# RWKV, feed-forward, forgetting-attention and mixture-of-experts trunk with final norm

A Trainium2 kernel in Tile, and a series of changes to it. Each change is traced through the code, then its result is given.

The kernel keeps 256 tokens of 1024 features in two `res` tiles and adds the output of four blocks to them: RWKV, a feed-forward block, attention with a forget gate, and a mixture of eight experts. A `Weights` object streams weight tiles into rotating `raw` slots and splits each into a high and a low part, and three matmuls per product (`mm3`, `mm3s`) restore precision. Every PSUM tile has the tag `ps`, which has eight slots of one bank each. The experts run in an unrolled loop over the first 128 tokens of each, and a conditional loop serves the rest when `top` exceeds 127. The scheduler orders engines and DMAs from the tiles' reads and writes and gives a slot back after the last access to its tile.

## The inputs

The reference program's inputs, by name, type and shape:

~~~text
x: float32 [1, 256, 1024]
norm_g: float32 [2, 2, 1024]
final_g: float32 [1024]
rwkv_mu: float32 [1, 6, 1024]
rwkv_w_rkv: float32 [1, 3, 1024, 1024]
rwkv_w0: float32 [1, 1024]
rwkv_w1: float32 [1, 1024, 64]
rwkv_w2: float32 [1, 64, 1024]
rwkv_a0: float32 [1, 1024]
rwkv_a1: float32 [1, 1024, 64]
rwkv_a2: float32 [1, 64, 1024]
rwkv_g1: float32 [1, 1024, 128]
rwkv_g2: float32 [1, 128, 1024]
rwkv_k_k: float32 [1, 1024]
rwkv_k_a: float32 [1, 1024]
rwkv_r_k: float32 [1, 16, 64]
rwkv_gn_g: float32 [1, 1024]
rwkv_gn_b: float32 [1, 1024]
rwkv_w_o: float32 [1, 1024, 1024]
fox_w_in: float32 [1, 1024, 4112]
fox_b_f: float32 [1, 16]
fox_q_gain: float32 [1, 64]
fox_k_gain: float32 [1, 64]
fox_w_o: float32 [1, 1024, 1024]
ffn_w_gu: float32 [1, 1024, 7168]
ffn_w_down: float32 [1, 3584, 1024]
moe_w_router: float32 [1, 1024, 8]
moe_w_gu: float32 [1, 8, 1024, 7168]
moe_w_down: float32 [1, 8, 3584, 1024]
~~~

## The kernel

This version passes the check below. Parts that the changes do not touch are left out, as marked.

~~~python
import math
from contextlib import ExitStack
import numpy as np
import concourse.bass as bass
import concourse.tile as tile
from concourse import mybir
from concourse._compat import with_exitstack
F32 = mybir.dt.float32
F32R = mybir.dt.float32r
I32 = mybir.dt.int32
AF = mybir.ActivationFunctionType
ALU = mybir.AluOpType
AX = mybir.AxisListType
PSUM = bass.MemoryType.PSUM
DRAM = bass.MemoryType.DRAM
D = 1024
T = 256
H = 16
HD = 64
F = 3584
E = 8
KB = D // 128
FB = F // 128
NU = 45
OPT = dict(
    whole='rv',
    sb=2,
    nu=45,
    q1='sync',
    q2='sync',
    q3='sync',
    q4='sync',
    t0=19.0,
    slack=0.0,
# ... lines 35 to 42 left out
    order='m11 xr b10 b01 o00 c11 s1 m00 m01 m10 v01 c01 s0 o01 f01 xv v00 o11 o10 ev '
          'b00 b11 c10 f00 f10 c00 xk h f11 L v11 g1 D1 D0 O g0 w F hg d '
          'v10 ')
NRA = 3
NRB = 4
NWH = 4
NWL = 3
N_EARLY = 62
AHEAD = 200
GN_EPS = 64e-5
RMS_EPS = 1e-6
DECAY_C = math.exp(-0.5)
_C = {}
_off = 0
for _n, _w in (("ident", 128), ("tri_in", 128), ("tri_ex", 128), ("gmask", 128), ("cind", 2), ("odd16", 1),
               ("tri_full", 256), ("amask", 256), ("tri_strict", 128), ("ones", 128), ("iota", 128), ("half", 128), ("tie", 64)):
    _C[_n] = (_off, _off + _w)
    _off += _w
CW = _off
C_RWKV = (0, _C["odd16"][1])
C_FOX = (_C["tri_full"][0], _C["amask"][1])
C_MOE = (_C["tri_strict"][0], CW)
# ... lines 65 to 69 left out
    def put(n, a):
        c[:, _C[n][0]:_C[n][1]] = a
# ... lines 72 to 88 left out
def bcast_rows(ap1d, n, off, parts=128):
    return bass.AP(tensor=ap1d.tensor, offset=ap1d.offset + off, ap=[[0, parts], [1, n]])
@with_exitstack
def tile_trunk(ctx: ExitStack, tc: tile.TileContext, x, norm_g, final_g, mu, w_rkv, w0, w1, w2, a0, a1, a2,
# ... lines 93 to 95 left out
    cpool = ctx.enter_context(tc.tile_pool(name="cpool", bufs=1))
    spool = ctx.enter_context(tc.tile_pool(name="spool", bufs=2))
    psum = ctx.enter_context(tc.tile_pool(name="psum", bufs=8, space=PSUM))
    dpool = ctx.enter_context(tc.tile_pool(name="dpool", bufs=1, space=DRAM))
    def ps(name="ps"):
        return psum.tile([128, 512], F32, name=name, tag="ps")
    res = [cpool.tile([128, D], F32, name=f"res{t}") for t in range(2)]
    nc.sync.dma_start(res[0], x[0, 0:128, :])
    ctile = {}
    def load_consts(pool, rng):
        t = pool.tile([128, rng[1] - rng[0]], F32, name=f"C{rng[0]}")
        nc.scalar.dma_start(t, cst[:, rng[0]:rng[1]])
        ctile[rng] = t
    def cc(n, lo=0, hi=None, parts=slice(0, 128)):
        a, b = _C[n]
        for rng, t in ctile.items():
# ... lines 112 to 117 left out
    epsr = cpool.tile([128, 1], F32, name="epsr")
    nc.gpsimd.memset(epsr, GN_EPS)
    epsq = cpool.tile([128, 1], F32, name="epsq")
    nc.gpsimd.memset(epsq, RMS_EPS)
    NV = 12
    vstack = ExitStack()
    vstack.enter_context(tc.using_default_side("right"))
    vrow = vstack.enter_context(tc.tile_pool(name="vrowp", bufs=1)).tile([NV, D], F32, name="vrow")
# ... lines 126 to 129 left out
    vt = cpool.tile([128, KB, NV], F32, name="vt")
# ... lines 131 to 135 left out
    def vcol(row, k):
        return vt[:, k, row:row + 1]
    kpn = lambda w: w.rearrange("(k p) n -> p k n", p=128)
    class Weights:
# ... lines 140 to 144 left out
        def load(self):
            while self.free and self.nd < len(self.specs):
                src, (a, w) = self.specs[self.nd]
                pool = self.free.pop(0)
                t = pool.tile([128, a, w], F32, name="raw", tag="raw")
                (nc.gpsimd if self.nd >= N_EARLY and self.nd % 2 else nc.sync).dma_start(t, src)
                self.raw.append((t, pool))
                self.nd += 1
        def more(self, pool, n, once=False):
            if once:
                self.once = pool
            self.free += [pool] * n
            self.load()
        def split_ahead(self):
            self.load()
            while self.nsp < min(self.ng + self.la, len(self.specs)):
                self.split_next()
        def split_next(self):
            t, pool = self.raw.pop(0)
            hl = [sp.tile(list(t.shape), F32R, name=nm, tag=nm) for sp, nm in zip(self.sp, ("wh", "wl"))]
# ... lines 165 to 170 left out
        def get(self):
            self.load()
            while self.nsp < min(self.ng + 1 + self.la, len(self.specs)):
                self.split_next()
            self.ng += 1
            return self.out.pop(0)
    def split(src, hi, lo):
        nc.scalar.copy(hi, src)
        nc.vector.tensor_tensor(lo, src, hi.bitcast(F32), ALU.subtract)
    def mm3(o, lh, ll, rh, rl, first, last):
        nc.tensor.matmul(o, lh, rh, start=first, stop=False)
        nc.tensor.matmul(o, lh, rl, start=False, stop=False)
        nc.tensor.matmul(o, ll, rh, start=False, stop=last)
    def mm3s(o, wh, wl, xh, xl, first, last):
        nc.tensor.matmul(o, wh, xh, start=first, stop=False)
        nc.tensor.matmul(o, wh, xl, start=False, stop=False)
        nc.tensor.matmul(o, wl, xh, start=False, stop=last)
    def rms_stats(t):
        ss = spool.tile([128, 2], F32, name="ss", tag="ss", bufs=4)
        for i in range(2):
            nc.scalar.activation(ps("junk"), res[t][:, i * 512:(i + 1) * 512], AF.Square, accum_out=ss[:, i:i + 1])
        rs = spool.tile([128, 1], F32, name="rs", tag="rs", bufs=4)
        nc.vector.tensor_scalar(rs, ss[:, 1:2], 1.0 / D, RMS_EPS, ALU.mult, ALU.add)
        nc.scalar.activation(rs, ss[:, 0:1], AF.Sqrt, bias=rs, scale=1.0 / D)
        nc.vector.reciprocal(rs, rs)
        return rs
    def rms_T(uT, grow, t):
        n = KB // len(uT)
        rs = rms_stats(t)
        for hf in range(2):
            xn = spool.tile([128, 512], F32, name="xn", tag="xn")
            nc.scalar.activation(xn, res[t][:, hf * 512:(hf + 1) * 512], AF.Copy, scale=rs)
            p = ps("ptr")
            for j in range(4):
                nc.tensor.transpose(p[:, j * 128:(j + 1) * 128], xn[:, j * 128:(j + 1) * 128], ident)
            for i in range(4 // n):
                k = hf * 4 + i * n
                nc.vector.tensor_tensor(
                    uT[k // n][:, :, t * 128:(t + 1) * 128],
                    p[:, i * n * 128:(i + 1) * n * 128].rearrange("p (j t) -> p j t", t=128),
                    vt[:, k:k + n, grow:grow + 1].to_broadcast([128, n, 128]), ALU.mult)
    class Norm:
        def __init__(self, grow, u32, uh=None, ul=None):
            self.grow, self.u32, self.uh, self.ul = grow, u32, uh, ul
            self.rs, self.ss, self.late = [None] * 2, {}, []
        def stat(self, t, hf):
            if hf == 0 and t not in self.ss:
                self.ss[t] = spool.tile([128, 2], F32, name="ss", tag="ss", bufs=4)
            nc.scalar.activation(ps("junk"), res[t][:, hf * 512:(hf + 1) * 512], AF.Square,
                                 accum_out=self.ss[t][:, hf:hf + 1])
        def scale(self, t):
            if self.rs[t] is None:
                self.rs[t] = spool.tile([128, 1], F32, name="rs", tag="rs", bufs=4)
            rs, ss = self.rs[t], self.ss[t]
            nc.vector.tensor_scalar(rs, ss[:, 1:2], 1.0 / D, RMS_EPS, ALU.mult, ALU.add)
            nc.scalar.activation(rs, ss[:, 0:1], AF.Sqrt, bias=rs, scale=1.0 / D)
            nc.vector.reciprocal(rs, rs)
        def rows(self, t, hf):
            ts = slice(t * 128, (t + 1) * 128)
            p = ps("ptr")
            for j in range(4):
                k = hf * 4 + j
                nc.tensor.transpose(p[:, j * 128:(j + 1) * 128], res[t][:, k * 128:(k + 1) * 128], ident)
            u = self.u32[hf][:, :, ts]
            nc.vector.tensor_tensor(u, p.rearrange("p (j t) -> p j t", t=128),
                                    vt[:, hf * 4:hf * 4 + 4, self.grow:self.grow + 1].to_broadcast([128, 4, 128]),
                                    ALU.mult)
            if self.uh is not None:
                split(u, self.uh[hf][:, :, ts], self.ul[hf][:, :, ts])
        def added(self, t, hf):
            self.flush()
            self.late.append((t, hf))
        def flush(self):
            for t, hf in self.late:
                with tc.high_priority(offset=AHEAD):
                    self.rows(t, hf)
                    self.stat(t, hf)
                    if hf == 1:
                        self.scale(t)
            self.late = []
        def all(self):
            for t in range(2):
                for hf in range(2):
                    self.added(t, hf)
            self.flush()
        def across(self, pool):
# ... lines 257 to 260 left out
            rsb = pool.tile([128, T], F32, name="rsb")
            nc.vector.tensor_copy(rsb, p[:, 0:T])
            return rsb
    def norm_tiles(pool):
        return [[pool.tile([128, 4, T], F32 if n == "u32" else F32R, name=f"{n}{i}", tag=f"{n}{i}") for i in range(2)]
                for n in ("u32", "uh", "ul")]
    def add_res(t, nh, p):
        cs = slice(nh * 512, (nh + 1) * 512)
        with tc.high_priority(offset=AHEAD):
            nc.vector.tensor_tensor(res[t][:, cs], res[t][:, cs], p, ALU.add)
    def out_proj_part(pw, W, k0, a, lhs, norm=None):
        ws = [W.get() for _ in range(2)]
        for t in range(2):
# ... lines 274 to 280 left out
    def sq_specs(w, a, n0=0, nhs=2):
        return [(kpn(w)[:, i * a:(i + 1) * a, n0 + nh * 512:n0 + (nh + 1) * 512], (a, 512))
                for nh in range(nhs) for i in range(KB // a)]
    def op_specs(w, a):
        return [(kpn(w)[:, i * a:(i + 1) * a, nh * 512:(nh + 1) * 512], (a, 512))
                for i in range(KB // a) for nh in range(2)]
# ... lines 287 to 303 left out
    CH = [(0, 1024), (1024, 1024), (2048, 1024), (3072, 512)]
# ... lines 305 to 313 left out
    def rwkv():
        es = ExitStack()
        qpool = es.enter_context(tc.tile_pool(name="rq", bufs=8))
        xpool = es.enter_context(tc.tile_pool(name="rx", bufs=2))
        mpool = es.enter_context(tc.tile_pool(name="rm", bufs=2))
        wsp = es.enter_context(tc.tile_pool(name="rws", bufs=OPT["sb"]))
        upool = es.enter_context(tc.tile_pool(name="ru", bufs=OPT["nu"]))
        lpool = es.enter_context(tc.tile_pool(name="rl", bufs=2))
        wraw = es.enter_context(tc.tile_pool(name="rwr", bufs=4))
        U2 = lambda shape, name, dt=F32: upool.tile(shape, dt, name=name, tag="u")
# ... lines 324 to 330 left out
        def mark(*key):
            done[key] = now[0]
        def free(n, kind):
            stock[kind].extend([now[0]] * n)
        def last(n, *key):
            calls[key] = calls.get(key, 0) + 1
            return calls[key] == n
# ... lines 338 to 408 left out
        hw = lpool.tile([65, T], F32, name="hw", bufs=1)
        ha = lpool.tile([65, T], F32, name="ha", bufs=1)
        hg = lpool.tile([128, T], F32, name="hg", bufs=1)
        nc.gpsimd.memset(hw[64:65, :], 1.0)
        nc.gpsimd.memset(ha[64:65, :], 1.0)
        def lora_w(parts, name):
            w = qpool.tile([128, KB, 128], F32, name=name, tag="Q")
            wm = qpool.tile([128, KB, 128], F32, name=name + "m", tag="Q")
# ... lines 417 to 464 left out
        def mixed(key, n):
# ... lines 466 to 470 left out
            for i in range(4):
                yield "W", ("d", i)
                if i % pair == 0:
                    yield "Q" if key == "k" else "U", 1 if whole else 2
                    tiles = [pool.tile([128, 2 * pair, T], F32 if whole else F32R, name=f"x{key}{nm}",
# ... lines 476 to 502 left out
        def wload(i):
            raw[i] = wraw.tile([128, 2, 512], F32, name="raw", tag="raw")
            nc.sync.dma_start(raw[i], specs[i][0])
# ... lines 506 to 512 left out
        def weights():
            ns = []
            for i, key in enumerate(wkey):
# ... lines 516 to 525 left out
                hi, lo = (wsp.tile([128, 2, 512], F32R, name=nm, tag=nm) for nm in ("wh", "wl"))
# ... lines 527 to 591 left out
        def decay_w(nh):
# ... lines 593 to 605 left out
            PC[nh] = lpool.tile([64, 8, 4], F32, name="PC", tag="PC")
            Mab[nh] = mpool.tile([64, 4, 8, 64], F32, name="Mab")
            nhc[nh] = w2s, a2s, kkb, kab, rkb
            mark("dw", nh)
        def operands(nh, t):
# ... lines 611 to 647 left out
            rn = lpool.tile([128, 8], F32, name="rn")
# ... lines 649 to 681 left out
            for par in range(2):
                Q[nh, t, par] = qpool.tile([128, 4, 2, 128], F32, name="Q", tag="Q")
# ... lines 684 to 696 left out
            bsum[nh, t] = lpool.tile([128, 8], F32, name="bs", tag=f"bs{nh}{t}", bufs=1)
# ... lines 698 to 712 left out
        BKT = {}
# ... lines 714 to 753 left out
        def solve(nh):
# ... lines 755 to 758 left out
            dU, dW = (dpool.tile([2, 32, 32, 32], F32, name=f"{n}{nh}") for n in ("dU", "dW"))
# ... lines 760 to 764 left out
            U = xpool.tile([128, 32, 32], F32, name="U", tag="x4")
            W = U2([128, 16, 32], "W")
# ... lines 767 to 774 left out
            for s in range(1, 31):
                n, w = (s + 1) // 2, 31 - s
                yield "V", 0.25 + 2 * n * w / 960
                tm = lpool.tile([128, 128], F32, name="tm", tag="tm", bufs=2)
# ... lines 779 to 790 left out
            w22 = xpool.tile([32, 32, 32], F32, name="w22", tag="x4")
# ... lines 792 to 823 left out
        def chain(nh, par):
            g3 = lambda a: h3(a)[:, par:8:2, :]
            yield "W", ("v", nh)
            for c in range(4):
# ... lines 828 to 844 left out
                if c < 3:
                    yield "G", cost_g(256), "i"
                    sp = lpool.tile([64, 4, 64], F32, name="sp", tag="sp", bufs=3)
                    nc.gpsimd.tensor_tensor(sp, g3(v)[0:64], PCb, ALU.mult)
                yield "A", cost_a(256)
                rh = lpool.tile([64, 256], F32, name="rh", tag="rh", bufs=3)
# ... lines 851 to 858 left out
                if c < 3:
# ... lines 860 to 866 left out
                    tmp = lpool.tile([64, 4, 64], F32, name="st", tag="st", bufs=2)
# ... lines 868 to 878 left out
                if last(2, "chain", nh, c):
                    free(3, "U")
        def gates(nh):
            yield "W", OPT["gateg"]
            yield "U", 4
# ... lines 884 to 902 left out
        def finish(nh, t):
            yield "W", ("chain", nh, 0, 2 * t + 1), ("chain", nh, 1, 2 * t + 1), ("gate", nh), ("bonus", nh, t)
            y = yt[nh, t]
            yield "U", 4
            st = lpool.tile([128, 16], F32, name="gst", tag="gst", bufs=3)
            mean, rstd = st[:, 0:8], st[:, 8:16]
            yield "V", 2 * cost_v(512) + 0.07
            nc.vector.tensor_reduce(mean, h3(y), AX.X, ALU.add)
            nc.vector.tensor_scalar(mean, mean, 1.0 / HD, None, ALU.mult)
            nc.vector.tensor_tensor(h3(y), h3(y), mean[:, :, None].to_broadcast([128, 8, HD]), ALU.subtract)
            yield "A", cost_a(512)
            sq = U2([128, 512], "ysq")
            nc.scalar.activation(sq, y, AF.Square)
            yield "V", cost_v(512), "i"
            nc.vector.tensor_tensor(y, y, gnb[nh], ALU.mult)
            yield "V", cost_v(512)
            nc.vector.tensor_reduce(rstd, h3(sq), AX.X, ALU.add)
            yield "A", 0.2, "q"
            nc.scalar.activation(rstd, rstd, AF.Sqrt, bias=epsr[:, 0:1], scale=1.0 / HD)
            yield "V", 0.07 + 2 * cost_v(512)
            nc.vector.reciprocal(rstd, rstd)
            nc.vector.tensor_tensor(h3(y), h3(y), rstd[:, :, None].to_broadcast([128, 8, HD]), ALU.mult)
            nc.vector.tensor_tensor(y, y, vsb[nh, t], ALU.add)
            yield "B", 1
            yield "P", 0.44
            p = ps("pz")
            ts = slice(t * 128, (t + 1) * 128)
            for j in range(4):
                nc.tensor.transpose(p[:, j * 128:(j + 1) * 128], y[:, j * 128:(j + 1) * 128], ident)
            yield "V", 0.85
            z = U2([128, 4, 128], "z")
            for j in range(4):
                nc.vector.scalar_tensor_tensor(z[:, j, :], p[:, j * 128:(j + 1) * 128], vcol(10, nh * 4 + j),
                                               gT[nh, j // 2][:, j % 2, ts], ALU.add, ALU.mult)
            free(1, "B")
            zh[nh, t] = U2([128, 4, 128], f"zh{nh}{t}", F32R)
            zl[nh, t] = U2([128, 4, 128], f"zl{nh}{t}", F32R)
            yield "A", cost_a(512)
            nc.scalar.copy(zh[nh, t], z)
            yield "V", cost_v(512)
            nc.vector.tensor_tensor(zl[nh, t], z, zh[nh, t].bitcast(F32), ALU.subtract)
            free(6 if last(2, "fin", nh) else 4, "U")
            mark("fin", nh, t)
# ... lines 946 to 984 left out
    def ffn(W, npool, next_norm):
        es = ExitStack()
        pool = es.enter_context(tc.tile_pool(name="ff", bufs=1, reuse_waits="tile"))
# ... lines 988 to 991 left out
        rot = es.enter_context(tc.tile_pool(name="ffr", bufs=2, reuse_waits="tile"))
        hh = [pool.tile([128, 4, T], F32R, name=f"hh{c}") for c in range(7)]
        hl = [pool.tile([128, 4, T], F32R, name=f"hl{c}") for c in range(7)]
        late = []
        for c in range(7):
# ... lines 997 to 1009 left out
            for t in range(2):
                sg = spool.tile([128, 512], F32, name="sg", tag="xn")
                nc.scalar.activation(sg, pgu[0][t], AF.Silu, scale=norm.rs[t])
                hm = rot.tile([128, 512], F32, name="hm")
# ... lines 1014 to 1023 left out
        for cs_ in [[c] for c in range(12)] + [[12, 13]]:
            ws = {c: W.get() for c in cs_}
            for t in range(2):
                ts = slice(t * 128, (t + 1) * 128)
                for nh in range(2):
                    ns = slice(nh * 512, (nh + 1) * 512)
                    for c in cs_:
                        for k in range(2):
# ... lines 1032 to 1041 left out
        es.close()
        return norm2
    def fox(W, npool, norm, norm2):
        es = ExitStack()
        pool = es.enter_context(tc.tile_pool(name="fx", bufs=1, reuse_waits="tile"))
        rot = es.enter_context(tc.tile_pool(name="fxr", bufs=2, reuse_waits="tile"))
        load_consts(pool, C_FOX)
        wf = pool.tile([128, KB, H], F32, name="wf")
        nc.gpsimd.dma_start(wf, kpn(f_w_in[0])[:, :, 4 * D:4 * D + H])
        bfb = pool.tile([128, H], F32, name="bfb")
        nc.gpsimd.dma_start(bfb, bcast_rows(f_bf, H, 0))
        gains = pool.tile([64, 2], F32, name="gains")
        nc.gpsimd.dma_start(gains[:, 0:1], f_qg.rearrange("o d -> d o"))
        nc.gpsimd.dma_start(gains[:, 1:2], f_kg.rearrange("o d -> d o"))
        nc.gpsimd.tensor_scalar(gains[:, 0:1], gains[:, 0:1], HD ** -0.5, None, ALU.mult)
        u32, uh, ul = norm.u32, norm.uh, norm.ul
        rs = norm.rs
        qT = pool.tile([65, H, T], F32, name="qT")
        kT = pool.tile([65, H, T], F32, name="kT")
        nc.gpsimd.memset(qT[64:65], 1.0)
        lf = pool.tile([128, 2, H], F32, name="lf")
        def forget():
            for t in range(2):
                p = ps("pf")
                for k in range(KB):
                    i, j = divmod(k, 4)
                    nc.tensor.matmul(p[:, 0:H], u32[i][:, j, t * 128:(t + 1) * 128], wf[:, k, :],
                                     start=(k == 0), stop=(k == KB - 1))
                z = rot.tile([128, H], F32, name="fz")
                nc.vector.scalar_tensor_tensor(z, p[:, 0:H], rs[t], bfb, ALU.mult, ALU.add)
                e = rot.tile([128, H], F32, name="fe")
                nc.scalar.activation(e, z, AF.Abs)
                nc.scalar.activation(e, e, AF.Exp, scale=-1.0)
                nc.scalar.activation(e, e, AF.Ln, bias=1.0)
                nc.vector.scalar_tensor_tensor(lf[:, t, :], z, 0.0, e, ALU.min, ALU.subtract)
        def cumul():
# ... lines 1078 to 1080 left out
            ct = pool.tile([H, T], F32, name="ct")
            nc.vector.tensor_scalar(ct, p[0:H, 0:T], -1.0, None, ALU.mult)
            dc = dpool.tile([1, H, T], F32, name="dc")
            nc.gpsimd.dma_start(dc[0], ct)
            nc.gpsimd.dma_start(kT[64:65], dc)
        h3 = lambda a: a.rearrange("p (h d) -> p h d", d=HD)
        def tokmajor(sink):
            pp = [ps("pp") for _ in range(2)]
            ws = [W.get() for _ in range(2)]
            for t in range(2):
                ts = slice(t * 128, (t + 1) * 128)
                for k in range(KB):
                    i, j = divmod(k, 4)
                    mm3(pp[t], uh[i][:, j, ts], ul[i][:, j, ts], ws[i][0][:, j, :], ws[i][1][:, j, :],
                        k == 0, k == KB - 1)
            return [sink(t, pp[t]) for t in range(2)]
        def qk_norm(t, pp):
            sq = ps("sq")
            nc.scalar.activation(sq, pp, AF.Square, scale=rs[t])
            rq = rot.tile([128, 8], F32, name="rsq")
            nc.vector.tensor_reduce(rq, h3(sq), AX.X, ALU.add)
            nc.scalar.activation(rq, rq, AF.Sqrt, bias=epsq, scale=1.0 / HD)
            nc.vector.reciprocal(rq, rq)
            nc.vector.tensor_scalar(rq, rq, rs[t], None, ALU.mult)
            qn = rot.tile([128, 512], F32, name="qn", tag="qn", bufs=4)
            nc.vector.tensor_tensor(h3(qn), h3(pp), rq[:, :, None].to_broadcast([128, 8, HD]), ALU.mult)
            return qn
        def qk_T(dst, gi, nh, qns):
            for t in range(2):
                p = ps("pqt")
                for j in range(4):
                    nc.tensor.transpose(p[:, j * 128:(j + 1) * 128], qns[t][:, j * 128:(j + 1) * 128], ident)
                for par in range(2):
                    h0 = nh * 8 + par
                    nc.scalar.activation(dst[0:64, h0:h0 + 7:2, t * 128:(t + 1) * 128],
                                         p[par * 64:par * 64 + 64, :].rearrange("p (h t) -> p h t", t=128), AF.Copy,
                                         scale=gains[:, gi:gi + 1])
        vtm = [pool.tile([128, D], F32, name=f"vtm{t}") for t in range(2)]
        oh = [None] * 2
        ol = [pool.tile([128, 4, T], F32R, name=f"ol{i}") for i in range(2)]
        ogs = []
        def og():
            wh, wl = W.get()
            p = ps("pog")
            for fb in range(2):
                fs = slice(fb * 128, (fb + 1) * 128)
                for k in range(KB):
                    mm3s(p[:, fb * T:(fb + 1) * T], wh[:, k, fs], wl[:, k, fs],
                         uh[k // 4][:, k % 4, :], ul[k // 4][:, k % 4, :], k == 0, k == KB - 1)
            s = pool.tile([128, 2, T], F32, name=f"og{len(ogs)}")
            nc.vector.tensor_tensor(s, p.rearrange("p (a t) -> p a t", a=2),
                                    rsb[:, None, :].to_broadcast([128, 2, T]), ALU.mult)
            nc.scalar.activation(s, s, AF.Tanh, scale=0.5)
            ogs.append(s)
        S, ST, PO = {}, {}, {}
        def scores(h):
            pS = ps("pS")
            nc.tensor.matmul(pS[:, 0:128], qT[:, h, 0:128], kT[:, h, 0:128], start=True, stop=True)
            nc.tensor.matmul(pS[:, 128:384], qT[:, h, 128:256], kT[:, h, :], start=True, stop=True)
            s = S[h] = rot.tile([128, 384], F32, name="s", tag="qn", bufs=4)
            m = rot.tile([128, 4], F32, name="m", tag="m", bufs=4)
            for i, (a, b) in enumerate(((0, 128), (128, 384))):
                mk = cc("amask", 128, 256) if i == 0 else cc("amask")
                nc.vector.tensor_tensor_reduce(out=s[:, a:b], in0=pS[:, a:b], in1=mk, scale=1.0, scalar=-3e38,
                                               op0=ALU.add, op1=ALU.max, accum_out=m[:, i:i + 1])
            nc.vector.tensor_scalar(m[:, 0:2], m[:, 0:2], -1.0, None, ALU.mult)
            for i, (a, b) in enumerate(((0, 128), (128, 384))):
                nc.scalar.activation(s[:, a:b], s[:, a:b], AF.Exp, bias=m[:, i:i + 1], accum_out=m[:, 2 + i:3 + i])
            nc.vector.reciprocal(m[:, 2:4], m[:, 2:4])
            for i, (a, b) in enumerate(((0, 128), (128, 384))):
                nc.vector.tensor_scalar(s[:, a:b], s[:, a:b], m[:, 2 + i:3 + i], 0.5, ALU.mult, ALU.mult)
        def probT(h):
            s = S.pop(h)
            pT = ps("pT")
            for j in range(3):
                nc.tensor.transpose(pT[:, j * 128:(j + 1) * 128], s[:, j * 128:(j + 1) * 128], ident)
            ST[h] = rot.tile([128, 384], F32, name="sT", tag="sT", bufs=3)
            nc.scalar.copy(ST[h], pT[:, 0:384])
        def values(h):
# ... lines 1160 to 1166 left out
            if hx == 1:
                of = rot.tile([128, T], F32, name="of")
                nc.vector.scalar_tensor_tensor(of, ogs[pair // 2][:, pair % 2, :], 1.0, po[:, 0:T], ALU.add, ALU.mult)
                if pair % 4 == 0:
                    oh[pair // 4] = npool.tile([128, 4, T], F32R, name=f"oh{pair // 4}", tag=f"u32{pair // 4}")
                split(of, oh[pair // 4][:, pair % 4, :], ol[pair // 4][:, pair % 4, :])
        pend = None
        for gi, dst in ((1, kT), (0, qT)):
            for nh in range(2):
# ... lines 1176 to 1178 left out
                else:
# ... lines 1180 to 1182 left out
                    qk_T(*pend)
                pend = (dst, gi, nh, qns)
        for nh in range(2):
            tokmajor(lambda t, pp: nc.scalar.activation(vtm[t][:, nh * 512:(nh + 1) * 512], pp, AF.Copy, scale=rs[t]))
            if nh == 0:
                qk_T(*pend)
        pw = None
        for step in range(H + 3):
# ... lines 1191 to 1198 left out
            if step == 12:
                norm2.u32 = [npool.tile([128, 4, T], F32, name=f"mu32{i}", tag=f"ul{i}") for i in range(2)]
                pw = [[ps("pwo") for _ in range(2)] for _ in range(2)]
                out_proj_part(pw, W, 0, 4, lambda k, t: (oh[0][:, k % 4, t * 128:(t + 1) * 128],
                                                         ol[0][:, k % 4, t * 128:(t + 1) * 128]))
        out_proj_part(pw, W, 4, 4, lambda k, t: (oh[1][:, k % 4, t * 128:(t + 1) * 128],
                                                 ol[1][:, k % 4, t * 128:(t + 1) * 128]), norm2)
        norm2.flush()
        es.close()
    def moe(W, npool, mpool, norm, last_stats):
        es = ExitStack()
        mob = es.enter_context(tc.tile_pool(name="mob", bufs=NRB, reuse_waits="tile"))
        hpool = es.enter_context(tc.tile_pool(name="mhp", bufs=3, reuse_waits="tile"))
        W.more(hpool, 3, once=True)
        W.more(mob, NRB)
        pool = es.enter_context(tc.tile_pool(name="mo", bufs=1, reuse_waits="tile"))
        gate = pool.tile([128, 2, E], F32, name="gate")
        pos = pool.tile([128, 2, E], F32, name="pos")
        rot = es.enter_context(tc.tile_pool(name="mor", bufs=2, reuse_waits="tile"))
        small = lambda shape, name: pool.tile(shape, F32, name=name)
        prep = ExitStack()
        prep.enter_context(tc.high_priority(offset=AHEAD))
        lg, rk = small([128, 2, E], "lg"), small([128, 2, E], "rk")
        m1, m2, sel, tm = (small([128, 2, E], n) for n in ("m1", "m2", "sel", "tmE"))
        vv = small([128, 4, 2], "vv")
        B4 = [128, E, E]
        for t in range(2):
            p = ps("plg")
            for k in range(KB):
                nc.tensor.matmul(p[:, 0:E], norm.u32[k // 4][:, k % 4, t * 128:(t + 1) * 128], wr[:, k, :],
                                 start=(k == 0), stop=(k == KB - 1))
            nc.vector.tensor_scalar(lg[:, t, :], p[:, 0:E], norm.rs[t], None, ALU.mult)
            other = lg[:, t, None, :].to_broadcast(B4)
            mine = lg[:, t, :, None].to_broadcast(B4)
            gt, eq = (spool.tile([128, 512], F32, name=n, tag="xn")[:, 0:E * E].rearrange("p (a b) -> p a b", a=E)
                      for n in ("gt", "eq"))
# ... lines 1235 to 1247 left out
        uh, ul = ([npool.tile([128, D], F32R, name=f"m{n}{t}", tag=f"{n}{t}") for t in range(2)] for n in ("uh", "ul"))
        for hf in range(2):
# ... lines 1250 to 1254 left out
            for t in range(2):
                u = spool.tile([128, 512], F32, name="mu_", tag="xn")
                nc.vector.scalar_tensor_tensor(u, res[t][:, cs], norm.rs[t], p, ALU.mult, ALU.mult)
                split(u, uh[t][:, cs], ul[t][:, cs])
        def gates():
            nc.vector.tensor_scalar(m1, rk, 0.0, None, ALU.is_equal)
            nc.vector.tensor_scalar(m2, rk, 1.0, None, ALU.is_equal)
# ... lines 1262 to 1276 left out
        cnti = pool.tile([1, E], I32, name="cnti")
# ... lines 1278 to 1280 left out
        fold = pool.tile([128, 128], F32R, name="fold")
# ... lines 1282 to 1284 left out
        slots = pool.tile([128, 2, 128], F32, name="slots")
        prep.close()
        def gather(pcols, shorts):
            n = len(pcols)
            ohs = npool.tile([128, 2, 2, 2, 128], F32R, name="ohs", tag="u320")
            for i in range(n):
                nc.vector.scalar_tensor_tensor(slots[:, i, :], cc("half"), shorts[i], cc("iota"), ALU.mult, ALU.add)
            for t in range(2):
                for i in range(n):
                    nc.vector.tensor_scalar(ohs[:, 0, t, i, :], cc("iota"), pcols[i](t), None, ALU.is_equal)
                    nc.vector.tensor_scalar(ohs[:, 1, t, i, :], slots[:, i, :], pcols[i](t), None, ALU.is_equal)
            g = rot.tile([128, KB, 2, 128, 2], F32R, name="xg", bufs=1)
            for part, src in enumerate((uh, ul)):
                for k2 in range(4):
                    p = ps("pgx")
                    for j in range(2):
                        k = k2 * 2 + j
                        for t in range(2):
                            nc.tensor.matmul(p[:, j * n * 128:(j + 1) * n * 128], src[t][:, k * 128:(k + 1) * 128],
                                             ohs[:, 0, t, 0:n, :], start=(t == 0), stop=(t == 1))
                    nc.scalar.copy(g[:, k2 * 2:k2 * 2 + 2, 0:n, :, part],
                                   p[:, 0:2 * n * 128].rearrange("p (j i t) -> p j i t", j=2, i=n))
            po = ps("poh")
            for i in range(n):
                for t in range(2):
                    nc.tensor.transpose(po[:, (i * 2 + t) * 128:(i * 2 + t + 1) * 128], ohs[:, 1, t, i, :].bitcast(F32),
                                        ident)
            ohT = rot.tile([128, 2, 2, 128], F32R, name="ohT")
            nc.scalar.copy(ohT[:, 0:n], po[:, 0:n * 256].rearrange("p (i t s) -> p i t s", i=n, t=2))
            return ohT, g
        def mm(o, l, r, first=False, last=False):
            nc.tensor.matmul(o, l, r, start=first, stop=last, skip_group_check=True)
        def pair(W, many, blocks, lhs, out, arms, todo):
            ws = [W.get() for _ in range(2)]
            def passes(short):
# ... lines 1320 to 1338 left out
        def folded(p, b):
            gc = npool.tile([128, 512], F32R, name="gc", tag=f"u32{b}")
            nc.scalar.copy(gc, p)
            return lambda short: short and mm(p, fold, gc, last=True)
        def up_chunk(c, W, g, i, many, todo, arms):
            n0, w = CH[c]
            nb, a = w // 512, 2048 // w
            todo, arms = list(todo), list(arms)
            pgu, sgs, pht = [], [], []
            def first_half():
                for b in range(nb):
                    sg = spool.tile([128, 512], F32, name="sg", tag="xn")
                    nc.scalar.activation(sg, pgu[0][b], AF.Silu)
                    sgs.append(sg)
            def second_half():
                for b in range(nb):
                    nc.vector.tensor_tensor(sgs[b], sgs[b], pgu[1][b], ALU.mult)
            def transposes(is_short):
                pht[:] = pht or [ps("pht") for _ in range(nb)]
                for b in range(nb):
                    for j in range(4):
                        o, x = pht[b][:, j * 128:(j + 1) * 128], sgs[b][:, j * 128:(j + 1) * 128]
                        if is_short:
                            mm(o, x, evens, True, True)
                        else:
                            nc.tensor.transpose(o, x, ident)
            def parts():
                for b in range(nb):
                    h = hidden(n0 // 512 + b)
                    split(pht[b].rearrange("p (j t) -> p j t", j=4), h[:, :, :, 0], h[:, :, :, 1])
            for gu in range(2):
                p = [ps("pgu") for _ in range(nb)]
                pgu.append(p)
                for q in range(KB // a // 2):
                    blocks = [(ti, j, (q * 2 + ti) * a + j) for ti in range(2) for j in range(a)]
                    pair(W, many, blocks, lambda k: g[:, k, i], p, arms.pop(0) if arms else [],
                         ([first_half] if gu == 1 and q == 0 else []) + (todo.pop(0) if todo else []))
                arms = [[folded(x, b) for b, x in enumerate(p)] + (arms.pop(0) if arms else [])]
            return [[second_half], [parts]], [arms[0], [transposes]]
        def down(W, many, todo, arms):
            acc = [ps("acc") for _ in range(2)]
            todo, arms = list(todo), list(arms)
            for q in range(7):
                blocks = [(ti, j, (q * 2 + ti) * 2 + j) for ti in range(2) for j in range(2)]
                pair(W, many, blocks, lambda f: hidden(f // 4)[:, f % 4], acc, arms.pop(0) if arms else [],
                     todo.pop(0) if todo else [])
            return acc
        def scatter(acc, ohT, i, gcol):
            y = [npool.tile([128, 2, 512], F32R, name="y", tag=f"u32{nh}") for nh in range(2)]
            for nh in range(2):
                split(acc[nh], y[nh][:, 0], y[nh][:, 1])
            for t in range(2):
                for nh in range(2):
                    cs = slice(nh * 512, (nh + 1) * 512)
                    p = ps("psc")
                    nc.tensor.matmul(p, ohT[:, i, t, :], y[nh][:, 0], start=True, stop=False)
                    nc.tensor.matmul(p, ohT[:, i, t, :], y[nh][:, 1], start=False, stop=True)
                    nc.vector.scalar_tensor_tensor(res[t][:, cs], p, gcol(t), res[t][:, cs], ALU.mult, ALU.add)
        hx = []
        def hidden(c):
            while len(hx) <= c:
                t = (hpool if hx else pool).tile([128, 2, 4, 128, 2], F32R, name="hx", tag="raw" if hx else "hx")
                hx.extend((t[:, 0], t[:, 1]))
            return hx[c]
        def most():
            mx = pool.tile([128, 1], F32, name="mx")
            nc.vector.tensor_reduce(mx, pos.rearrange("p t e -> p (t e)"), AX.X, ALU.max)
            p = ps("pmx")
            nc.tensor.transpose(p[0:1, 0:128], mx, ident)
            mi = pool.tile([1, 1], F32, name="mi")
            nc.vector.tensor_reduce(mi, p[0:1, 0:128], AX.X, ALU.max)
            mii = pool.tile([1, 1], I32, name="mii")
            nc.vector.tensor_copy(mii, mi)
            return nc.values_load(mii, min_val=0, max_val=T - 1)
        ec = pool.tile([128, 1], F32, name="ec")
        nc.gpsimd.memset(ec, 0.0)
        pcol = lambda e: lambda t: pos[:, t, e:e + 1]
        with tc.high_priority(offset=AHEAD):
            g = gather([pcol(0), pcol(1)], [short[:, 0:1], short[:, 1:2]])
        todo, arms = [[gates]], []
        for e in range(E):
            many = nc.values_load(cnti[0:1, e:e + 1], engines=(mybir.EngineType.PE,), min_val=0, max_val=T)
            for c in range(len(CH)):
                todo, arms = up_chunk(c, W, g[1], e % 2, many, todo, arms)
            nxt = {}
            if e % 2 == 1 and e + 1 < E:
                todo.append([lambda: nxt.update(g=gather([pcol(e + 1), pcol(e + 2)], [short[:, e + 1:e + 2], short[:, e + 2:e + 3]]))])
            acc = down(W, many, todo, arms)
            todo, arms = [[lambda acc=acc, o=g[0], e=e: scatter(acc, o, e % 2, lambda t: gate[:, t, e:e + 1])]], []
            g = nxt.get("g", g)
            if e == 0:
                top = most()
        for fs in todo:
            for f in fs:
                f()
        nc.scalar.activation(small([128, 1], "pre"), acc[1][:, 0:1], AF.Sqrt, bias=epsq, scale=0.0)
        last_stats()
        with tc.If(top > 127):
            with tc.For_i(0, E, 1) as e:
                pick = rot.tile([128, 2, E], F32, name="pick")
                prod = rot.tile([128, 2, E], F32, name="prod")
                pg = rot.tile([128, 2, 2], F32, name="pg")
# ... lines 1441 to 1446 left out
                nc.vector.tensor_scalar(pg[:, 0, :], pg[:, 0, :], 128.0, None, ALU.subtract)
                g = gather([lambda t: pg[:, 0, t:t + 1]], [cc("iota", 0, 1)])
                dyn = lambda w: w[0, bass.ds(e, 1)].rearrange("o d n -> (o d) n")
                W2 = Weights([wraw] * NRA + [mob] * NRB, W.sp, expert_specs(dyn(m_gu), dyn(m_dn)), 2)
                todo, arms = [], []
                for c in range(len(CH)):
                    todo, arms = up_chunk(c, W2, g[1], 0, None, todo, arms)
                scatter(down(W2, None, todo, arms), g[0], 0, lambda t: pg[:, 1, t:t + 1])
            last_stats()
        es.close()
    if "rwkv" in stages:
        with tc.manual_schedule():
            rwkv()
    wes = ExitStack()
    tpool = lambda name, bufs: tc.tile_pool(name=name, bufs=bufs, reuse_waits="tile")
    fpool = wes.enter_context(tpool("fn", 1))
    wraw = wes.enter_context(tpool("wraw", NRA))
    specs = []
    if "ffn" in stages:
        specs += ffn_specs()
    if "fox" in stages:
        specs += fox_specs()
    if "moe" in stages:
        for e in range(E):
            specs += expert_specs(m_gu[0, e], m_dn[0, e])
    wsp = [wes.enter_context(tpool("wsph", NWH)), wes.enter_context(tpool("wspl", NWL))]
    W = Weights([wraw] * NRA, wsp, specs, 2)
    W.load()
    mpool = wes.enter_context(tpool("mn", 1))
    wr = mpool.tile([128, KB, E], F32, name="wr")
    load_consts(mpool, C_MOE)
    nc.gpsimd.dma_start(wr, kpn(m_wr[0]))
    fin = Norm(None, None)
    def last_stats():
        if "fin" in stages:
            for t in range(2):
                for hf in range(2):
                    fin.stat(t, hf)
                fin.scale(t)
    norm_moe = Norm(3, None)
    next_norm = lambda: Norm(2, *norm_tiles(fpool))
    if "ffn" in stages:
        norm_fox = ffn(W, fpool, next_norm)
    else:
        norm_fox = next_norm()
        norm_fox.all()
    if "fox" in stages:
        fox(W, fpool, norm_fox, norm_moe)
    else:
        norm_moe.u32 = [fpool.tile([128, 4, T], F32, name=f"mu32{i}", tag=f"ul{i}") for i in range(2)]
        norm_moe.all()
    if "moe" in stages:
        moe(W, fpool, mpool, norm_moe, last_stats)
    if "moe" not in stages:
        last_stats()
    wes.close()
    if "fin" in stages:
        gains = []
        for hf in range(2):
            p = ps("pfg")
            for j in range(4):
                nc.tensor.matmul(p[:, j * 128:(j + 1) * 128],
                                 vt[:, hf * 4 + j, 11:12].to_broadcast([128, 128]), ident, start=True, stop=True)
            gains.append(p)
    opool = ctx.enter_context(tc.tile_pool(name="out", bufs=4))
    for t in range(2):
        for hf in range(2):
            cs = slice(hf * 512, (hf + 1) * 512)
            o = res[t][:, cs]
            if "fin" in stages:
                o = opool.tile([128, 512], F32, name="o")
                nc.vector.scalar_tensor_tensor(o, res[t][:, cs], fin.rs[t], gains[hf], ALU.mult, ALU.mult)
            nc.sync.dma_start(out[0, t * 128:(t + 1) * 128, cs], o)
_INS = ['x', 'norm_g', 'final_g', 'rwkv_mu', 'rwkv_w_rkv', 'rwkv_w0', 'rwkv_w1', 'rwkv_w2', 'rwkv_a0', 'rwkv_a1',
        'rwkv_a2', 'rwkv_g1', 'rwkv_g2', 'rwkv_k_k', 'rwkv_k_a', 'rwkv_r_k', 'rwkv_gn_g', 'rwkv_gn_b', 'rwkv_w_o',
        'fox_w_in', 'fox_b_f', 'fox_q_gain', 'fox_k_gain', 'fox_w_o', 'ffn_w_gu', 'ffn_w_down',
        'moe_w_router', 'moe_w_gu', 'moe_w_down']
_OUTS = [((1, 256, 1024), 'float32')]
def kernel(**inputs):
    import numpy as _np
    import concourse.bacc as _bacc
    import concourse.tile as _tile
    from concourse import mybir as _mybir
    from concourse.bass_utils import run_bass_kernel_spmd as _run
    nc = _bacc.Bacc("TRN2", target_bir_lowering=False, num_devices=1)
    arrays, args = {}, []
    for name in _INS + ['consts']:
        a = make_consts() if name == 'consts' else _np.ascontiguousarray(inputs[name])
        arrays[f"in_{name}_dram"] = a
        args.append(nc.dram_tensor(f"in_{name}_dram", a.shape, _mybir.dt.from_np(a.dtype), kind="ExternalInput").ap())
    for i, (shape, dtype) in enumerate(_OUTS):
        dt = _mybir.dt.from_np(_np.dtype(dtype))
        args.append(nc.dram_tensor(f"out_{i}_dram", shape, dt, kind="ExternalOutput").ap())
    with _tile.TileContext(nc) as tc:
        tile_trunk(tc, *args)
    r = _run(nc, [arrays], core_ids=[0])
    return r.results[0]["out_0_dram"]
~~~

## The check

Each version is built for the chip and then run in the instruction-level simulator with its race detector on. The run must end, and the outputs must be finite and agree with the reference within bounds. A version can fail by a data race (a PSUM bank conflict among them), a semaphore race, a deadlock, NaN or inf, wrong values, a read of memory that it has not written, or a refusal by the build. The simulator fills memory that was never written with NaN and refuses most reads of bytes that still belong to an earlier tile. Tile gives a tile its slot at its first write; tiles of one tag take their slots in the order in which the code first writes them, while other ready work may be reordered; a deadlock over slots is found when the kernel is built.

## Change 1, to the kernel above

~~~diff
--- before.py
+++ after.py
@@ -43,8 +43,8 @@
     order='m11 xr b10 b01 o00 c11 s1 m00 m01 m10 v01 c01 s0 o01 f01 xv v00 o11 o10 ev '
           'b00 b11 c10 f00 f10 c00 xk h f11 L v11 g1 D1 D0 O g0 w F hg d '
           'v10 ')
-NRA = 3
-NRB = 4
+NRA = 4
+NRB = 3
 NWH = 4
 NWL = 3
 N_EARLY = 62
@@ -1045,6 +1045,10 @@
         es = ExitStack()
         pool = es.enter_context(tc.tile_pool(name="fx", bufs=1, reuse_waits="tile"))
         rot = es.enter_context(tc.tile_pool(name="fxr", bufs=2, reuse_waits="tile"))
+        qT, kT = [], []
+        for hf in range(2):
+            for n, l in (("qT", qT), ("kT", kT)):
+                l.append(pool.tile([65, 8, T], F32, name=f"{n}{hf}"))
         load_consts(pool, C_FOX)
         wf = pool.tile([128, KB, H], F32, name="wf")
         nc.gpsimd.dma_start(wf, kpn(f_w_in[0])[:, :, 4 * D:4 * D + H])
@@ -1056,9 +1060,8 @@
         nc.gpsimd.tensor_scalar(gains[:, 0:1], gains[:, 0:1], HD ** -0.5, None, ALU.mult)
         u32, uh, ul = norm.u32, norm.uh, norm.ul
         rs = norm.rs
-        qT = pool.tile([65, H, T], F32, name="qT")
-        kT = pool.tile([65, H, T], F32, name="kT")
-        nc.gpsimd.memset(qT[64:65], 1.0)
+        for q in qT:
+            nc.gpsimd.memset(q[64:65], 1.0)
         lf = pool.tile([128, 2, H], F32, name="lf")
         def forget():
             for t in range(2):
@@ -1082,7 +1085,8 @@
             nc.vector.tensor_scalar(ct, p[0:H, 0:T], -1.0, None, ALU.mult)
             dc = dpool.tile([1, H, T], F32, name="dc")
             nc.gpsimd.dma_start(dc[0], ct)
-            nc.gpsimd.dma_start(kT[64:65], dc)
+            for hf in range(2):
+                nc.gpsimd.dma_start(kT[hf][64:65], dc[:, hf * 8:hf * 8 + 8])
         h3 = lambda a: a.rearrange("p (h d) -> p h d", d=HD)
         def tokmajor(sink):
             pp = [ps("pp") for _ in range(2)]
@@ -1111,8 +1115,7 @@
                 for j in range(4):
                     nc.tensor.transpose(p[:, j * 128:(j + 1) * 128], qns[t][:, j * 128:(j + 1) * 128], ident)
                 for par in range(2):
-                    h0 = nh * 8 + par
-                    nc.scalar.activation(dst[0:64, h0:h0 + 7:2, t * 128:(t + 1) * 128],
+                    nc.scalar.activation(dst[nh][0:64, par:par + 7:2, t * 128:(t + 1) * 128],
                                          p[par * 64:par * 64 + 64, :].rearrange("p (h t) -> p h t", t=128), AF.Copy,
                                          scale=gains[:, gi:gi + 1])
         vtm = [pool.tile([128, D], F32, name=f"vtm{t}") for t in range(2)]
@@ -1135,8 +1138,9 @@
         S, ST, PO = {}, {}, {}
         def scores(h):
             pS = ps("pS")
-            nc.tensor.matmul(pS[:, 0:128], qT[:, h, 0:128], kT[:, h, 0:128], start=True, stop=True)
-            nc.tensor.matmul(pS[:, 128:384], qT[:, h, 128:256], kT[:, h, :], start=True, stop=True)
+            q, k = qT[h // 8][:, h % 8, :], kT[h // 8][:, h % 8, :]
+            nc.tensor.matmul(pS[:, 0:128], q[:, 0:128], k[:, 0:128], start=True, stop=True)
+            nc.tensor.matmul(pS[:, 128:384], q[:, 128:256], k, start=True, stop=True)
             s = S[h] = rot.tile([128, 384], F32, name="s", tag="qn", bufs=4)
             m = rot.tile([128, 4], F32, name="m", tag="m", bufs=4)
             for i, (a, b) in enumerate(((0, 128), (128, 384))):
@@ -1209,8 +1213,8 @@
         es = ExitStack()
         mob = es.enter_context(tc.tile_pool(name="mob", bufs=NRB, reuse_waits="tile"))
         hpool = es.enter_context(tc.tile_pool(name="mhp", bufs=3, reuse_waits="tile"))
+        W.more(mob, NRB)
         W.more(hpool, 3, once=True)
-        W.more(mob, NRB)
         pool = es.enter_context(tc.tile_pool(name="mo", bufs=1, reuse_waits="tile"))
         gate = pool.tile([128, 2, E], F32, name="gate")
         pos = pool.tile([128, 2, E], F32, name="pos")
~~~

The change splits `qT` and `kT` into two eight-head tiles allocated at the start of `fox`, sets `NRA` to 4 and `NRB` to 3, and offers `mob` to the weight loader before `hpool`. Two things are to be checked: whether the `raw` slots fit in SBUF and `hpool` is drained before `hidden` writes there, and whether each half of `qT` and `kT`, row 64 included, is written before `scores` reads it.

A raw tile is 8 KiB per partition: `tokmajor` reads 4 × 512 floats of it, `og` 8 × 256. `wraw` and `mob` still total 7 slots in `moe`, while `fox` sees 8 KiB less. Beside three `wraw` slots, `moe` already held `mob` 32, `hpool` 24, `hx` 8, `xg` 16, `ohT` 4, `fold` and `slots` 1.5, so 85.5 KiB; 77.5 remain. `fx` needs about 61, 32 of them the four halves, and `fxr` about 15: they fit. The tiles printed in `ffn` take 60: 56 in `hh` and `hl`, 4 in `hm`.

`load` serves `free` in order, so at most 4 `wraw` and 3 `mob` tiles precede `hpool`'s three in `self.raw`. Ten `get` calls pop them all. Chunks 0 and 1 make 16 calls before chunk 1's `parts` first writes `hidden(2)` into `hpool`, so the slots are drained.

`qk_T` writes `dst[nh][0:64, par:par + 7:2, ...]`: heads 0, 2, 4, 6 and 1, 3, 5, 7 of each half, for both `t`. The memset loop fills row 64 of both `qT` halves, and two DMAs fill it for `kT` from `dc`. `scores` indexes `h // 8` and `h % 8`, the same heads, behind those writes.

Verdict: it passes the check.

Result: the version passed the check.

## Change 2, to the kernel above

~~~diff
--- before.py
+++ after.py
@@ -216,8 +216,8 @@
         def stat(self, t, hf):
             if hf == 0 and t not in self.ss:
                 self.ss[t] = spool.tile([128, 2], F32, name="ss", tag="ss", bufs=4)
-            nc.scalar.activation(ps("junk"), res[t][:, hf * 512:(hf + 1) * 512], AF.Square,
-                                 accum_out=self.ss[t][:, hf:hf + 1])
+            junk = ps("junk") if self.grow is not None else spool.tile([128, 512], F32, name="junk", tag="xn")
+            nc.scalar.activation(junk, res[t][:, hf * 512:(hf + 1) * 512], AF.Square, accum_out=self.ss[t][:, hf:hf + 1])
         def scale(self, t):
             if self.rs[t] is None:
                 self.rs[t] = spool.tile([128, 1], F32, name="rs", tag="rs", bufs=4)
@@ -1205,7 +1205,7 @@
                                                  ol[1][:, k % 4, t * 128:(t + 1) * 128]), norm2)
         norm2.flush()
         es.close()
-    def moe(W, npool, mpool, norm, last_stats):
+    def moe(W, npool, mpool, norm, last_gains, finish):
         es = ExitStack()
         mob = es.enter_context(tc.tile_pool(name="mob", bufs=NRB, reuse_waits="tile"))
         hpool = es.enter_context(tc.tile_pool(name="mhp", bufs=3, reuse_waits="tile"))
@@ -1415,7 +1415,7 @@
         pcol = lambda e: lambda t: pos[:, t, e:e + 1]
         with tc.high_priority(offset=AHEAD):
             g = gather([pcol(0), pcol(1)], [short[:, 0:1], short[:, 1:2]])
-        todo, arms = [[gates]], []
+        todo, arms, gains = [[gates]], [], []
         for e in range(E):
             many = nc.values_load(cnti[0:1, e:e + 1], engines=(mybir.EngineType.PE,), min_val=0, max_val=T)
             for c in range(len(CH)):
@@ -1432,8 +1432,9 @@
             for f in fs:
                 f()
         nc.scalar.activation(small([128, 1], "pre"), acc[1][:, 0:1], AF.Sqrt, bias=epsq, scale=0.0)
-        last_stats()
-        with tc.If(top > 127):
+        with tc.If(top < 128) as arm:
+            finish(last_gains())
+        with arm.Else():
             with tc.For_i(0, E, 1) as e:
                 pick = rot.tile([128, 2, E], F32, name="pick")
                 prod = rot.tile([128, 2, E], F32, name="prod")
@@ -1452,7 +1453,7 @@
                 for c in range(len(CH)):
                     todo, arms = up_chunk(c, W2, g[1], 0, None, todo, arms)
                 scatter(down(W2, None, todo, arms), g[0], 0, lambda t: pg[:, 1, t:t + 1])
-            last_stats()
+            finish(last_gains())
         es.close()
     if "rwkv" in stages:
         with tc.manual_schedule():
@@ -1477,12 +1478,28 @@
     load_consts(mpool, C_MOE)
     nc.gpsimd.dma_start(wr, kpn(m_wr[0]))
     fin = Norm(None, None)
-    def last_stats():
+    def last_gains():
+        ps_ = []
         if "fin" in stages:
-            for t in range(2):
+            for hf in range(2):
+                p = ps("pfg")
+                for j in range(4):
+                    nc.tensor.matmul(p[:, j * 128:(j + 1) * 128],
+                                     vt[:, hf * 4 + j, 11:12].to_broadcast([128, 128]), ident, start=True, stop=True)
+                ps_.append(p)
+        return ps_
+    def finish(gains):
+        for t in range(2):
+            if "fin" in stages:
                 for hf in range(2):
                     fin.stat(t, hf)
                 fin.scale(t)
+            for hf in range(2):
+                cs = slice(hf * 512, (hf + 1) * 512)
+                o = res[t][:, cs]
+                if "fin" in stages:
+                    nc.vector.scalar_tensor_tensor(o, o, fin.rs[t], gains[hf], ALU.mult, ALU.mult)
+                nc.sync.dma_start(out[0, t * 128:(t + 1) * 128, cs], o)
     norm_moe = Norm(3, None)
     next_norm = lambda: Norm(2, *norm_tiles(fpool))
     if "ffn" in stages:
@@ -1496,27 +1513,10 @@
         norm_moe.u32 = [fpool.tile([128, 4, T], F32, name=f"mu32{i}", tag=f"ul{i}") for i in range(2)]
         norm_moe.all()
     if "moe" in stages:
-        moe(W, fpool, mpool, norm_moe, last_stats)
+        moe(W, fpool, mpool, norm_moe, last_gains, finish)
     if "moe" not in stages:
-        last_stats()
+        finish(last_gains())
     wes.close()
-    if "fin" in stages:
-        gains = []
-        for hf in range(2):
-            p = ps("pfg")
-            for j in range(4):
-                nc.tensor.matmul(p[:, j * 128:(j + 1) * 128],
-                                 vt[:, hf * 4 + j, 11:12].to_broadcast([128, 128]), ident, start=True, stop=True)
-            gains.append(p)
-    opool = ctx.enter_context(tc.tile_pool(name="out", bufs=4))
-    for t in range(2):
-        for hf in range(2):
-            cs = slice(hf * 512, (hf + 1) * 512)
-            o = res[t][:, cs]
-            if "fin" in stages:
-                o = opool.tile([128, 512], F32, name="o")
-                nc.vector.scalar_tensor_tensor(o, res[t][:, cs], fin.rs[t], gains[hf], ALU.mult, ALU.mult)
-            nc.sync.dma_start(out[0, t * 128:(t + 1) * 128, cs], o)
 _INS = ['x', 'norm_g', 'final_g', 'rwkv_mu', 'rwkv_w_rkv', 'rwkv_w0', 'rwkv_w1', 'rwkv_w2', 'rwkv_a0', 'rwkv_a1',
         'rwkv_a2', 'rwkv_g1', 'rwkv_g2', 'rwkv_k_k', 'rwkv_k_a', 'rwkv_r_k', 'rwkv_gn_g', 'rwkv_gn_b', 'rwkv_w_o',
         'fox_w_in', 'fox_b_f', 'fox_q_gain', 'fox_k_gain', 'fox_w_o', 'ffn_w_gu', 'ffn_w_down',
~~~

The change moves the final statistics, gain matmuls, scaling and output DMAs into both arms of an If/Else on `top`, scaling `res` in place and sending the final `junk` to `spool`. Two things are to be checked: whether `fin.ss` and `fin.rs`, shared by both arms, have valid slots and values in each, and whether each arm writes all of `out` from `res` after its last `scatter`.

`stat` makes `self.ss[t]` only where `t not in self.ss`, and `scale` makes `self.rs[t]` only where it is `None`. The If arm thus creates two tiles of each, and the Else arm writes the same four. Tags `ss` and `rs` have `bufs=4`, and `norm_moe` uses two of each. In either arm `stat(t, 0)` and `stat(t, 1)` write both columns before `scale(t)` reads them, and `scale` writes `rs` before the scaling reads it. Neither arm needs a value from the other. `junk` has no reader, so it rotates through the two `xn` slots.

The last expert's `scatter` runs in `for fs in todo:`, ahead of `tc.If(top < 128)`. The Else arm's scatters sit in its loop, ahead of `finish`. `finish` reads both halves of `res[t]` in `stat` before scaling either in place; the scheduler holds each write behind those reads and each DMA behind its write. Two `t` by two `hf` blocks of 128 × 512 cover 256 × 1024, and exactly one arm runs for any `top`.

Verdict: it passes the check.

Result: the version passed the check.

## Change 3, on top of change 2

~~~diff
--- before.py
+++ after.py
@@ -1423,6 +1423,8 @@
             nxt = {}
             if e % 2 == 1 and e + 1 < E:
                 todo.append([lambda: nxt.update(g=gather([pcol(e + 1), pcol(e + 2)], [short[:, e + 1:e + 2], short[:, e + 2:e + 3]]))])
+            if e == E - 1:
+                todo += [[], [lambda: gains.extend(last_gains())]]
             acc = down(W, many, todo, arms)
             todo, arms = [[lambda acc=acc, o=g[0], e=e: scatter(acc, o, e % 2, lambda t: gate[:, t, e:e + 1])]], []
             g = nxt.get("g", g)
@@ -1433,7 +1435,7 @@
                 f()
         nc.scalar.activation(small([128, 1], "pre"), acc[1][:, 0:1], AF.Sqrt, bias=epsq, scale=0.0)
         with tc.If(top < 128) as arm:
-            finish(last_gains())
+            finish(gains)
         with arm.Else():
             with tc.For_i(0, E, 1) as e:
                 pick = rot.tile([128, 2, E], F32, name="pick")
~~~

The change computes the final gains during the last expert's `down` and passes that `gains` list to `finish` in the If arm, while the Else arm still calls `last_gains`. Two things are to be checked: whether the eight `ps` slots suffice while the early `pfg` tiles stay live until the If arm, and whether `gains` holds both written tiles before `finish(gains)` reads them.

The early `pfg` tiles are written in the pair with `q == 3` of the last expert's `down`, outside the If, and hold 2 of the 8 `ps` slots. Their only reader is `finish(gains)` in the If arm. Because they were taken before the branch, giving them back must hold on both paths, so their release follows the whole If/Else.

The Else arm contains `with tc.For_i(0, E, 1) as e:`, which is placed as one block. Its body draws every PSUM tile from tag `ps`: one `gather` writes eight `pgx` tiles (two parts by four `k2`), then come `poh`, `pgu`, `pht`, `acc` and `psc`. They go round all 8 slots, and 8 − 2 = 6 are free. The loop waits for the `pfg` slots, those wait for the end of the If/Else, and that end waits for the loop. The circle closes.

For the second place, `gains.extend(last_gains())` stands in the fourth pair of `down`, and `last_gains` appends two tiles of four matmuls each, ahead of the If. Their contents are in order; the slots deadlock when the kernel is built.

Verdict: it deadlocks.

Result: the version deadlocked.

~~~text
DeadlockException: Deadlock detected!
Tile pgx_16042 (needed by I-16012, BassTileLoopBlock from kernel.py::1440) is waiting for a slot of tag 'ps' of pool 'psum' (bufs=8); only 2 of that tag's slots are held (by pfg_15812, pfg_15817), but this control-flow block can't start until as many are free as its body uses.
If the tiles on a line above must be live at the same time, raise bufs= for their tag or give some of them another tag.
  line 1542, in kernel: with _tile.TileContext(nc) as tc:
~~~
